# A change to a kernel

A Trainium2 kernel in raw Bass for eight cores. Each change is traced through the code before it is run; then its result is given, and at the end why.

## The inputs

From the reference program:

~~~python
D_MODEL = 1024
BATCH = 2
SEQ = 8192
DEPTH = 1
CHUNK = 64
N_LEFT_CHUNKS = 8
BAND = (N_LEFT_CHUNKS + 1) * CHUNK
MIX_WIDTH = D_MODEL
CONV_WIDTH = MIX_WIDTH // 2
ATTN_WIDTH = MIX_WIDTH - CONV_WIDTH
HEAD_DIM = 64
N_HEADS = ATTN_WIDTH // HEAD_DIM
CONV_KERNEL = 31
MAX_REL = 128
D_FF = 2816
FFN_CONV_KERNEL = 3
IN_COLS = 2 * CONV_WIDTH + 3 * ATTN_WIDTH
EPS = 1e-6
NEG_INF = -1e30
kernel_name = "chunk_causal_conformer_hybrid_block"
def setup_inputs(seed: int = 0) -> dict:
    key = jax.random.key(seed)
    ks = jax.random.split(key, 20)
    L = DEPTH
    nrm = jax.random.normal
    f32 = jnp.float32
    return {
        "x": nrm(ks[0], (BATCH, SEQ, D_MODEL), f32),
        "norm_mix_pre": 1.0 + 0.05 * nrm(ks[1], (L, D_MODEL), f32),
        "w_in": nrm(ks[2], (L, D_MODEL, IN_COLS), f32) * D_MODEL ** -0.5,
        "conv_dw_w": nrm(ks[3], (L, CONV_KERNEL, CONV_WIDTH), f32) * CONV_KERNEL ** -0.5,
        "conv_dw_b": 0.01 * nrm(ks[4], (L, CONV_WIDTH), f32),
        "conv_ln_g": 1.0 + 0.05 * nrm(ks[5], (L, CONV_WIDTH), f32),
        "conv_ln_b": 0.01 * nrm(ks[6], (L, CONV_WIDTH), f32),
        "rel_bias": 0.5 * nrm(ks[7], (L, N_HEADS, 2 * MAX_REL + 1), f32),
        "w_out": nrm(ks[8], (L, MIX_WIDTH, D_MODEL), f32) * MIX_WIDTH ** -0.5,
        "norm_mix_post": 1.0 + 0.05 * nrm(ks[9], (L, D_MODEL), f32),
        "norm_ffn_pre": 1.0 + 0.05 * nrm(ks[10], (L, D_MODEL), f32),
        "w_up": nrm(ks[11], (L, D_MODEL, 2 * D_FF), f32) * D_MODEL ** -0.5,
        "ffn_dw_w": nrm(ks[12], (L, FFN_CONV_KERNEL, 2 * D_FF), f32) * FFN_CONV_KERNEL ** -0.5,
        "ffn_dw_b": 0.01 * nrm(ks[13], (L, 2 * D_FF), f32),
        "w_down": nrm(ks[14], (L, D_FF, D_MODEL), f32) * D_FF ** -0.5,
        "norm_ffn_post": 1.0 + 0.05 * nrm(ks[15], (L, D_MODEL), f32),
    }
~~~

## The kernel

This version passes the check below. Parts that the changes do not touch are left out, as marked.

~~~python
import numpy as np
from contextlib import ExitStack
import concourse.bass as bass
import concourse.mybir as mybir
from concourse.bass_utils import run_bass_kernel_spmd
F32 = mybir.dt.float32
BF16 = mybir.dt.bfloat16
AF = mybir.ActivationFunctionType
ALU = mybir.AluOpType
D = 1024
NT = 21
NQ = 17
QC = NQ * 128
OWN = 2048
DFF = 2816
EPS = 1e-6
DEBUG = False
class Sched:
    def __init__(self, nc, es):
        self.nc = nc
        self.es = es
        self.eng = {"pe": nc.tensor, "act": nc.scalar, "dve": nc.vector,
                    "pool": nc.gpsimd, "sp": nc.sync}
        self.sem = {e: es.enter_context(nc.semaphore("s_" + e)) for e in self.eng}
        self.cnt = {e: 0 for e in self.eng}
        self.known = {e: {} for e in self.eng}
        self.res = {}
        self.dsem = {}
        self.ninst = {e: 0 for e in self.eng}
    def _need(self, e, tok, out):
        if tok is None:
            return
        sem, name, val, peng = tok
        if peng == "pe" and e == "pe":
            return
        if self.known[e].get(name, 0) >= val:
            return
        cur = out.get(name)
        if cur is None or cur[2] < val:
            out[name] = tok
    def _emit_waits(self, e, need):
        for name, tok in need.items():
            self.eng[e].wait_ge(tok[0], tok[2])
            self.known[e][name] = tok[2]
    def _deps(self, e, reads, writes):
# ... lines 46 to 57 left out
    def _record(self, tok, reads, writes):
        for r in reads:
            st = self.res.setdefault(r, {"w": None, "r": {}})
            cur = st["r"].get(tok[1])
            if cur is None or cur[2] < tok[2]:
                st["r"][tok[1]] = tok
        for w in writes:
            self.res[w] = {"w": tok, "r": {}}
    def op(self, e, fn, reads=(), writes=()):
        self._deps(e, reads, writes)
        ins = fn()
        self.cnt[e] += 1
        ins.then_inc(self.sem[e], 1)
        tok = (self.sem[e], "s_" + e, self.cnt[e], e)
        self._record(tok, reads, writes)
        self.ninst[e] += 1
        return tok
    def mm(self, fn, reads=(), writes=(), last=True):
        e = "pe"
        self._deps(e, reads, writes)
        ins = fn()
        self.ninst[e] += 1
        if last:
            self.cnt[e] += 1
            ins.then_inc(self.sem[e], 1)
            tok = (self.sem[e], "s_pe", self.cnt[e], e)
        else:
            tok = (self.sem[e], "s_pe", self.cnt[e] + 1, e)
        self._record(tok, reads, writes)
        return tok
    def dma(self, q, slot, fn, reads=(), writes=()):
        if slot not in self.dsem:
            self.dsem[slot] = [self.es.enter_context(self.nc.semaphore("d_" + slot)), 0]
        self._deps(q, reads, writes)
        inss = fn()
        if not isinstance(inss, (list, tuple)):
            inss = [inss]
        ds = self.dsem[slot]
        for ins in inss:
            ins.then_inc(ds[0], 16)
            ds[1] += 16
        tok = (ds[0], "d_" + slot, ds[1], None)
        self._record(tok, reads, writes)
        return tok
    def fence(self, engines=("pe", "act", "dve", "pool", "sp")):
        toks = []
        for f in self.eng:
            if self.cnt[f] > 0:
                toks.append((self.sem[f], "s_" + f, self.cnt[f], f))
        for slot, ds in self.dsem.items():
# ... lines 108 to 116 left out
def build_program():
    nc = bass.Bass("TRN2", target_bir_lowering=False)
    dr = lambda name, shape, dt=F32, kind="ExternalInput": nc.dram_tensor(name, shape, dt, kind=kind).ap()
# ... lines 120 to 132 left out
    out_d = dr("out", [OWN, D], F32, "ExternalOutput")
    h1s = nc.dram_tensor("h1s", [OWN, D], F32).ap()
    dbg = {}
    with ExitStack() as es:
        S = Sched(nc, es)
        big = es.enter_context(nc.sbuf_tensor("big", [128, 51200], F32))
        def view(off, shape, dt):
            n = int(np.prod(shape))
            esz = 4 if dt == F32 else 2
            nb = n * esz
            assert off % 4 == 0 and nb % 4 == 0 and off + nb <= 204800, (off, nb)
            ap = big[:, off // 4:(off + nb) // 4]
            if dt != F32:
                ap = ap.bitcast(dt)
            if len(shape) == 2:
                ap = ap.rearrange("p (a b) -> p a b", a=shape[0])
            elif len(shape) == 3:
                ap = ap.rearrange("p (a b c) -> p a b c", a=shape[0], b=shape[1])
            return ap
        def dump(name, ap, shape, dt, reads):
            if not DEBUG:
                return
            t = nc.dram_tensor("dbg_" + name, [128] + list(shape), dt, kind="ExternalOutput").ap()
            dbg[name] = t
            S.dma("sp", "dbg_" + name, lambda: nc.sync.dma_start(out=t, in_=ap), reads=reads)
# ... lines 158 to 161 left out
        gb = [view(o + i * 4096, [1024], F32) for i in range(4)]; o += 16384
        cw = view(o, [4, 31], F32); o += 496
        cvec = view(o, [4, 3], F32); o += 48
        fdw = view(o, [44, 4], F32); o += 704
        flag = view(o, [1], F32); o += 4
        stat = view(o, [448], F32); o += 1792
        nh1 = view(o, [1], F32); o += 4
        assert o <= 20480
        stat_i = [0]
        def newstat(n=1):
            i = stat_i[0]
            stat_i[0] += n
            assert stat_i[0] <= 448
            return i
# ... lines 176 to 188 left out
        R_U = 20480
        R_CAT = 53312
        R_KQV = 88128
        R_HG = 148880
        R_T = 166528
        u2T = view(R_U, [8, 2052], BF16)
# ... lines 195 to 200 left out
        def rstd_from(ssq_col, out_col, n_feat, reads):
            tmp = newstat()
            S.op("pool", lambda: nc.gpsimd.tensor_scalar(out=stat[:, tmp:tmp + 1], in0=stat[:, ssq_col:ssq_col + 1],
                                                        scalar1=1.0 / n_feat, scalar2=EPS, op0=ALU.mult, op1=ALU.add),
                 reads=reads, writes=[("st", tmp)])
            S.op("pool", lambda: nc.gpsimd.tensor_tensor(out=stat[:, out_col:out_col + 1], in0=stat[:, tmp:tmp + 1],
                                                        in1=nh1, op=ALU.pow),
                 reads=[("st", tmp), "nh"], writes=[("st", out_col)])
        def rstd_act(ssq_col, out_col, n_feat, reads):
            tmp = newstat()
            S.op("act", lambda: nc.scalar.activation(out=stat[:, tmp:tmp + 1], in_=stat[:, ssq_col:ssq_col + 1], func=AF.Ln,
                                                     scale=1.0 / n_feat, bias=EPS),
                 reads=reads, writes=[("st", tmp)])
            S.op("act", lambda: nc.scalar.activation(out=stat[:, out_col:out_col + 1], in_=stat[:, tmp:tmp + 1], func=AF.Exp,
                                                     scale=-0.5),
                 reads=[("st", tmp)], writes=[("st", out_col)])
        with ExitStack() as psA:
            PP = [psA.enter_context(nc.psum_tensor("pp%d" % i, [128, 2, 512], F32)) for i in range(3)]
            pf = [PP[i // 2][:, i % 2, :] for i in range(6)]
            ptb2 = psA.enter_context(nc.psum_tensor("ptb2", [128, 2, 1024], BF16))
            ptb = [ptb2[:, i, :] for i in range(2)]
            pfi = [0]
            def nbank():
                i = pfi[0] % 6
                pfi[0] += 1
                return i
# ... lines 227 to 236 left out
            def a1_late_setup():
                for k in range(8):
                    S.dma("pool", "w_inb%d" % k, lambda k=k: nc.gpsimd.dma_start(out=W_in[:, k, 0:1536], in_=w_in_v[:, k, 0:1536]),
                          writes=[("W_in", k, 1)])
                S.op("pool", lambda: nc.gpsimd.memset(hglu[:, :, 0:30], 0.0), writes=["hglu_pad"])
                S.op("pool", lambda: nc.gpsimd.memset(V1[:, :, :, 64:65], 1.0), writes=["V1ones"])
                S.op("pool", lambda: nc.gpsimd.tensor_scalar(out=V1[:, 0:5, :, 64:65], in0=V1[:, 0:5, :, 64:65],
                                                            scalar1=flag[:, 0:1], scalar2=1e-30, op0=ALU.mult, op1=ALU.max),
                     reads=["flag", "V1ones"], writes=["V1ones"])
# ... lines 246 to 251 left out
            def a1_dma(ti):
                gi, j, w, lastj = tile_info[ti]
                if w < 4:
                    return
                xt = xt_ring[w % 4]
                S.dma("sp", "xt%d" % (w % 4), lambda: nc.sync.dma_start(out=xt, in_=xw[w * 128:(w + 1) * 128, :]),
                      writes=[("xt", w % 4)])
            def a1_s1a(ti):
                gi, j, w, lastj = tile_info[ti]
                xt = xt_ring[w % 4]; xk = ("xt", w % 4)
                ub = ub_ring[w % 4]; ubk = ("ub", w % 4)
                c_ssq, c_r = newstat(), newstat()
                S.op("act", lambda: nc.scalar.activation(out=junk, in_=xt, func=AF.Square, accum_out=stat[:, c_ssq:c_ssq + 1]),
                     reads=[xk], writes=["junk", ("st", c_ssq)])
                rstd_from(c_ssq, c_r, D, [("st", c_ssq)])
                S.op("dve", lambda: nc.vector.scalar_tensor_tensor(out=ub, in0=xt, scalar=stat[:, c_r:c_r + 1], in1=gb[0],
                                                                   op0=ALU.mult, op1=ALU.mult),
                     reads=[xk, ("st", c_r), ("gb", 0)], writes=[ubk])
            def a1_s1b(ti):
                gi, j, w, lastj = tile_info[ti]
                ub = ub_ring[w % 4]; ubk = ("ub", w % 4)
                pt = ptb[w % 2]; ptk = ("ptb", w % 2)
                for k in range(8):
                    S.mm(lambda k=k: nc.tensor.transpose(out=pt[:, k * 128:(k + 1) * 128], in_=ub[:, k * 128:(k + 1) * 128],
                                                         identity=ident_b),
                         reads=[ubk, "ident_b"], writes=[ptk], last=(k == 7))
            def a1_s2(ti):
                gi, j, w, lastj = tile_info[ti]
                ut = uT_ring[gi % 3]
                pt = ptb[w % 2]; ptk = ("ptb", w % 2)
                S.op("act", lambda: nc.scalar.copy(out=ut[:, :, j * 128:(j + 1) * 128],
                                                   in_=pt[:, :].rearrange("p (k t) -> p k t", k=8)),
                     reads=[ptk], writes=[("uT", gi % 3)])
            def a1_proj(gi, hooks):
                t0, nt, full = groups[gi]
                N = nt * 128
# ... lines 288 to 291 left out
                def maybe_hook():
                    nblk[0] += 1
                    if hooks and nblk[0] > 2:
                        hooks.pop(0)()
                def proj_block(col0):
                    maybe_hook()
                    b = nbank()
                    for k in range(8):
                        S.mm(lambda k=k: nc.tensor.matmul(pf[b][:, :N], lhsT=W_in[:, k, col0:col0 + 128],
                                                          rhs=ut[:, k, :N], start=(k == 0), stop=(k == 7)),
                             reads=[("W_in", k, 0 if col0 >= 1536 else 1), utk], writes=[("pf", b)], last=(k == 7))
                    return b
# ... lines 304 to 390 left out
            E = view(R_T + 26624, [8, 640], BF16)
# ... lines 392 to 394 left out
            def build_E(h):
                et = etmp[h % 2]; ek = ("etmp", h % 2)
                S.dma("sp", "et%d" % (h % 2), lambda: nc.sync.dma_start(out=et, in_=biasT_d[h]), writes=[ek])
                S.op("dve", lambda: nc.vector.tensor_tensor(out=et, in0=et, in1=maskT, op=ALU.add), reads=[ek, "maskT"], writes=[ek])
                S.op("act", lambda: nc.scalar.activation(out=E[:, h, :], in_=et, func=AF.Exp), reads=[ek], writes=[("E", h)])
# ... lines 400 to 403 left out
            for gi in a2_order:
                t0, nt, full = groups[gi]
                N = nt * 128
                ct0 = (t0 - 4) * 128
                for c in range(4):
# ... lines 409 to 414 left out
                    S.op("act", lambda b=b, c=c: nc.scalar.activation(out=cf[:, c, :N], in_=pf[b][:, :N], func=AF.Identity,
                                                                      bias=cvec[:, c, 0:1], scale=1.0),
                         reads=[("pf", b), "cvec"], writes=[("cf", c)])
                    S.op("act", lambda b=b, c=c: nc.scalar.activation(out=csq[:, c, :N], in_=pf[b][:, :N], func=AF.Square,
                                                                      bias=cvec[:, c, 0:1], scale=1.0),
                         reads=[("pf", b), "cvec"], writes=[("csq", c)])
                    S.op("dve", lambda c=c: nc.vector.tensor_copy(out=cb[:, c, :N], in_=cf[:, c, :N]),
                         reads=[("cf", c)], writes=[("cb", c)])
                    if e_pending:
                        build_E(e_pending.pop(0))
                b1 = nbank()
                for c in range(4):
                    S.mm(lambda c=c, b1=b1: nc.tensor.matmul(pf[b1][:, :N], lhsT=ones_b, rhs=cb[:, c, :N], start=(c == 0), stop=(c == 3)),
                         reads=["ones_b", ("cb", c)], writes=[("pf", b1)], last=(c == 3))
                b2 = nbank()
                for c in range(4):
                    S.mm(lambda c=c, b2=b2: nc.tensor.matmul(pf[b2][:, :N], lhsT=ones_b, rhs=csq[:, c, :N], start=(c == 0), stop=(c == 3)),
                         reads=["ones_b", ("csq", c)], writes=[("pf", b2)], last=(c == 3))
                S.op("act", lambda b1=b1: nc.scalar.mul(out=mean[:, :N], in_=pf[b1][:, :N], mul=1.0 / 512), reads=[("pf", b1)], writes=["mean"])
                S.op("dve", lambda: nc.vector.tensor_tensor(out=var[:, :N], in0=mean[:, :N], in1=mean[:, :N], op=ALU.mult),
                     reads=["mean"], writes=["var", "rstdv"])
                S.op("dve", lambda b2=b2: nc.vector.scalar_tensor_tensor(out=var[:, :N], in0=pf[b2][:, :N], scalar=1.0 / 512, in1=var[:, :N],
                                                                         op0=ALU.mult, op1=ALU.subtract),
                     reads=[("pf", b2), "var"], writes=["var"])
                S.op("dve", lambda: nc.vector.tensor_scalar(out=var[:, :N], in0=var[:, :N], scalar1=0.0, scalar2=EPS, op0=ALU.max, op1=ALU.add),
                     reads=["var"], writes=["var"])
                S.op("act", lambda: nc.scalar.activation(out=var[:, :N], in_=var[:, :N], func=AF.Ln), reads=["var"], writes=["var"])
                S.op("act", lambda: nc.scalar.activation(out=rstdv[:, :N], in_=var[:, :N], func=AF.Exp, scale=-0.5),
                     reads=["var"], writes=["var", "rstdv"])
                def norm_block(c, N=N, ct0=ct0, gi=gi):
                    z = zt[c % 2]; zk = ("zt", c % 2)
                    S.op("pool", lambda: nc.gpsimd.tensor_tensor(out=z[:, :N], in0=cf[:, c, :N], in1=mean[:, :N], op=ALU.subtract),
                         reads=[("cf", c), "mean"], writes=[zk])
                    S.op("dve", lambda: nc.vector.tensor_tensor(out=z[:, :N], in0=z[:, :N], in1=rstdv[:, :N], op=ALU.mult),
                         reads=[zk, "rstdv"], writes=[zk])
                    S.op("act", lambda: nc.scalar.activation(out=conv_outT[:, c, ct0:ct0 + N], in_=z[:, :N], func=AF.Silu,
                                                             scale=cvec[:, c, 1:2], bias=cvec[:, c, 2:3]),
                         reads=[zk, "cvec"], writes=[("coT", c, gi)])
                if gi == a2_order[-1]:
                    a3_hooks.append(lambda f=norm_block: [f(c) for c in range(4)])
                else:
                    for c in range(4):
                        norm_block(c)
# ... lines 458 to 468 left out
            def load_wout():
                if wout_loaded[0]:
                    return
                wout_loaded[0] = True
                for k in range(8):
                    S.dma("pool", "w_out%d" % k, lambda k=k: nc.gpsimd.dma_start(out=W_out[:, k, :], in_=w_out_v[:, k, :]),
                          writes=[("W_out", k)] + a2_keys)
            obank = [ptb[i][:, :].bitcast(F32) for i in range(2)]
            LA = 2
            QL = 32
            S.op("pool", lambda: nc.gpsimd.memset(attn_outT[:, :, 0:128 - QL], 0.0), writes=[("aoT", 4, "pad")])
            for gi, (n0, nt, full) in enumerate(groups):
                if not full:
                    continue
                if n0 == 4 and nt == 1:
                    kts = [4, 3, 2, 1, 0]
                    for hp in range(4):
# ... lines 486 to 489 left out
                        for hh in range(2):
                            p0 = hh * 64
                            for j, kt in enumerate(kts):
                                S.mm(lambda hh=hh, p0=p0, j=j, kt=kt: nc.tensor.matmul(
                                    pp[:, hh, j * QL:(j + 1) * QL], lhsT=kT[p0:p0 + 64, hp, kt * 128:(kt + 1) * 128],
                                    rhs=qT[p0:p0 + 64, hp, 128 - QL:128], start=(j == 0), stop=(j == 4), skip_group_check=True),
                                     reads=[("kT", hp, g) for g in range(6)] + [("qT", hp, g) for g in range(1, 6)],
                                     writes=ppk, last=(hh == 1 and j == 4))
                        S.op("act", lambda: nc.scalar.activation(out=pT[:, :, 0:5 * QL], in_=pp[:, :, 0:5 * QL], func=AF.Exp),
                             reads=ppk, writes=[pk])
                        ev = E[:, 2 * hp:2 * hp + 2, :].rearrange("p h (j x) -> p h j x", x=128)[:, :, :, 128 - QL:128]
                        S.op("dve", lambda: nc.vector.tensor_tensor(
                            out=pT[:, :, 0:5 * QL].rearrange("p h (j x) -> p h j x", x=QL),
                            in0=pT[:, :, 0:5 * QL].rearrange("p h (j x) -> p h j x", x=QL), in1=ev, op=ALU.mult),
                             reads=[pk, ("E", 2 * hp), ("E", 2 * hp + 1)], writes=[pk])
                        for hh in range(2):
                            h = 2 * hp + hh
                            for j, kt in enumerate(kts):
                                S.mm(lambda hh=hh, h=h, j=j, kt=kt: nc.tensor.matmul(
                                    obank[hh][0:QL, 0:65], lhsT=pT[:, hh, j * QL:(j + 1) * QL], rhs=V1[:, kt, h, :],
                                    start=(j == 0), stop=(j == 4), skip_group_check=True),
                                     reads=[pk, ("V1", kt), "V1ones"], writes=[("ptb", hh)], last=(j == 4))
                            rd = rden[0:QL, hh * 4:hh * 4 + 1]
                            rk = ("rden", hh)
                            S.op("dve", lambda hh=hh, rd=rd: nc.vector.reciprocal(out=rd, in_=obank[hh][0:QL, 64:65]),
                                 reads=[("ptb", hh)], writes=[rk])
                            S.op("dve", lambda hh=hh, rd=rd, h=h: nc.vector.tensor_tensor(
                                out=attn_tok[0:QL, 0, h * 64:(h + 1) * 64], in0=obank[hh][0:QL, 0:64],
                                in1=rd.to_broadcast([QL, 64]), op=ALU.mult),
                                 reads=[("ptb", hh), rk], writes=[("atok", h)])
                    pt = ptb[0]; ptk = ("ptb", 0)
                    for c in range(4):
                        S.mm(lambda c=c: nc.tensor.transpose(out=pt[:, c * QL:(c + 1) * QL], in_=attn_tok[0:QL, 0, c * 128:(c + 1) * 128],
                                                             identity=ident_b[0:QL, 0:QL]),
                             reads=[("atok", h_) for h_ in range(8)] + ["ident_b"], writes=[ptk], last=(c == 3))
                    S.op("act", lambda: nc.scalar.copy(out=attn_outT[:, :, 128 - QL:128],
                                                       in_=pt[:, 0:4 * QL].rearrange("p (c t) -> p c t", c=4)),
                         reads=[ptk, ("aoT", 4, "pad")], writes=[("aoT", 4)])
                    continue
                n1 = n0 + nt - 1
                steps = [(hp, kt) for hp in range(4) for kt in range(n0 - 4, n1 + 1)]
                info = {}
                def emit_score(si):
# ... lines 533 to 536 left out
                    for hh in range(2):
                        p0 = hh * 64
                        S.mm(lambda hh=hh, p0=p0: nc.tensor.matmul(pp[:, hh, :Nq], lhsT=kT[p0:p0 + 64, hp, kt * 128:(kt + 1) * 128],
                                                                   rhs=qT[p0:p0 + 64, hp, (a - 4) * 128:(bq - 3) * 128],
                                                                   start=True, stop=True),
                             reads=[("kT", hp, g) for g in range(6)] + [("qT", hp, g) for g in range(1, 6)],
                             writes=[("pf", 2 * (si % 3)), ("pf", 2 * (si % 3) + 1)], last=(hh == 1))
                    info[si] = (a, bq, Nq)
                for si in range(min(LA, len(steps))):
                    emit_score(si)
                for si, (hp, kt) in enumerate(steps):
                    if si + LA < len(steps):
                        emit_score(si + LA)
                    a, bq, Nq = info[si]
                    if a3_hooks and si >= 2:
                        a3_hooks.pop(0)()
                    elif not a3_hooks:
# ... lines 554 to 556 left out
                    pT = pT_ring[si % 3]; pk = ("pT", si % 3)
                    S.op("act", lambda: nc.scalar.activation(out=pT[:, :, :Nq], in_=pp[:, :, :Nq], func=AF.Exp),
                         reads=ppk, writes=[pk])
                    S.op("dve", lambda: nc.vector.tensor_tensor(out=pT[:, :, :Nq], in0=pT[:, :, :Nq],
                                                                in1=E[:, 2 * hp:2 * hp + 2, (a - kt) * 128:(bq - kt + 1) * 128], op=ALU.mult),
                         reads=[pk, ("E", 2 * hp), ("E", 2 * hp + 1)], writes=[pk])
                    for hh in range(2):
                        h = 2 * hp + hh
                        for n in range(a, bq + 1):
                            first = (kt == n0 - 4 and n == a)
                            lastmm = (kt == n1 and n == bq)
                            S.mm(lambda n=n, first=first, lastmm=lastmm, hh=hh, h=h: nc.tensor.matmul(
                                obank[hh][:, (n - n0) * 65:(n - n0) * 65 + 65], lhsT=pT[:, hh, (n - a) * 128:(n - a + 1) * 128],
                                rhs=V1[:, kt, h, :], start=first, stop=lastmm, skip_group_check=True),
                                 reads=[pk, ("V1", kt), "V1ones"], writes=[("ptb", hh)], last=(n == bq))
                    if kt == n1:
                        ov2 = ptb2[:, :, :].bitcast(F32)[:, :, 0:nt * 65].rearrange("p h (n d) -> p h n d", n=nt)
                        rd2 = rden[:, 0:8].rearrange("p (h n) -> p h n", h=2)[:, :, 0:nt]
                        S.op("dve", lambda: nc.vector.reciprocal(out=rd2.unsqueeze(3), in_=ov2[:, :, :, 64:65]),
                             reads=[("ptb", 0), ("ptb", 1)], writes=["rden2"])
                        S.op("dve", lambda: nc.vector.tensor_tensor(
                            out=attn_tok[:, 0:nt, 2 * hp * 64:(2 * hp + 2) * 64].rearrange("p n (h d) -> p h n d", h=2),
                            in0=ov2[:, :, :, 0:64], in1=rd2.unsqueeze(3).to_broadcast([128, 2, nt, 64]), op=ALU.mult),
                             reads=[("ptb", 0), ("ptb", 1), "rden2"], writes=[("atok", 2 * hp), ("atok", 2 * hp + 1)])
                for n in range(n0, n1 + 1):
                    pt = ptb[n % 2]; ptk = ("ptb", n % 2)
                    for c in range(4):
                        S.mm(lambda c=c, n=n, pt=pt: nc.tensor.transpose(out=pt[:, c * 128:(c + 1) * 128],
                                                                         in_=attn_tok[:, n - n0, c * 128:(c + 1) * 128], identity=ident_b),
                             reads=[("atok", h_) for h_ in range(8)] + ["ident_b"], writes=[ptk], last=(c == 3))
                    S.op("dve", lambda n=n, pt=pt: nc.vector.tensor_copy(out=attn_outT[:, :, (n - 4) * 128:(n - 3) * 128],
                                                                         in_=pt[:, 0:512].rearrange("p (c t) -> p c t", c=4)),
                         reads=[ptk], writes=[("aoT", n)])
            dump("aoT", attn_outT, [4, QC], BF16, [("aoT", n) for n in range(4, NT)])
            S.fence()
            for i in range(1, 4):
                S.dma("act", "c_g%d" % i, lambda i=i: nc.scalar.dma_start(out=gb[i], in_=gvec_d[i:i + 1, :].partition_broadcast(128)),
                      writes=[("gb", i)])
            xt_ring = [view(R_KQV + 16384 + i * 4096, [1024], F32) for i in range(3)]
            h1_ring = [view(R_KQV + 28672 + i * 4096, [1024], F32) for i in range(4)]
            ub_ring = [view(R_KQV + 45056 + i * 2048, [1024], BF16) for i in range(2)]
            junk = view(R_KQV + 49152, [1024], BF16)
            S.op("pool", lambda: nc.gpsimd.memset(u2T[:, :, 2050:2052], 0.0), writes=["u2T_pad"])
            O_WD = R_CAT
            O_ACT = O_WD + 45056
            O_WR = O_ACT + 45232
            NRING = 8
            PF = 6
            wring = [view(O_WR + i * 2048, [8, 128], BF16) for i in range(NRING)]
            w_up_v = w_up_d.rearrange("(k p) c -> p k c", p=128)
            seq = []
            for H in range(2):
                for j in range(22):
                    seq.append((H, j, 0))
                    seq.append((H, j, 1))
            def load_wup(si):
                H, j, isval = seq[si]
                cbk = (22 + j) if isval else j
                slot = si % NRING
                S.dma("pool", "wup%d" % slot, lambda: nc.gpsimd.dma_start(out=wring[slot], in_=w_up_v[:, :, cbk * 128:(cbk + 1) * 128]),
                      writes=[("wring", slot)])
            for si in range(PF):
                load_wup(si)
            def a4_s0(i):
                w = i + 4
                xt = xt_ring[i % 3]
                S.dma("sp", "xt4%d" % (i % 3), lambda: nc.sync.dma_start(out=xt, in_=xw[w * 128:(w + 1) * 128, :]),
                      writes=[("xt4", i % 3)])
                pp = PP[i % 3]
                for half in range(2):
                    for k in range(8):
                        src = conv_outT if k < 4 else attn_outT
                        S.mm(lambda k=k, half=half, src=src: nc.tensor.matmul(
                            pp[:, half, :], lhsT=src[:, k % 4, i * 128:(i + 1) * 128],
                            rhs=W_out[:, k, half * 512:(half + 1) * 512], start=(k == 0), stop=(k == 7)),
                             reads=[("W_out", k)] + ([("coT", k, g) for g in range(1, 6)] if k < 4 else [("aoT", w), ("aoT", 4, "pad")]),
                             writes=[("pf", 2 * (i % 3) + half)], last=(k == 7))
            def a4_s1(i):
                pp = PP[i % 3]
                xt = xt_ring[i % 3]; xk = ("xt4", i % 3)
                h1 = h1_ring[i % 4]; hk = ("h1", i % 4)
                c_sum, c_r = newstat(), newstat()
                S.op("act", lambda: nc.scalar.activation(out=junk.rearrange("p (a b) -> p a b", a=2), in_=pp[:, :, :], func=AF.Square,
                                                         accum_out=stat[:, c_sum:c_sum + 1]),
                     reads=[("pf", 2 * (i % 3)), ("pf", 2 * (i % 3) + 1)], writes=["junk4", ("st", c_sum)])
                rstd_act(c_sum, c_r, D, [("st", c_sum)])
                for half in range(2):
                    S.op("dve", lambda half=half: nc.vector.scalar_tensor_tensor(
                        out=h1[:, half * 512:(half + 1) * 512], in0=pp[:, half, :], scalar=stat[:, c_r:c_r + 1],
                        in1=gb[1][:, half * 512:(half + 1) * 512], op0=ALU.mult, op1=ALU.mult),
                         reads=[("pf", 2 * (i % 3) + half), ("st", c_r), ("gb", 1)], writes=[hk])
                S.op("dve", lambda: nc.vector.tensor_tensor(out=h1, in0=h1, in1=xt, op=ALU.add),
                     reads=[hk, xk], writes=[hk])
            def a4_s2(i):
                h1 = h1_ring[i % 4]; hk = ("h1", i % 4)
                ub = ub_ring[i % 2]; ubk = ("ub4", i % 2)
                if i >= 1:
                    S.dma("sp", "h1w%d" % (i % 4), lambda: nc.sync.dma_start(out=h1s[(i - 1) * 128:i * 128, :], in_=h1),
                          reads=[hk], writes=[("h1s", i - 1)])
                c2, c2r = newstat(), newstat()
                S.op("act", lambda: nc.scalar.activation(out=junk, in_=h1, func=AF.Square, accum_out=stat[:, c2:c2 + 1]),
                     reads=[hk], writes=["junk4", ("st", c2)])
                rstd_act(c2, c2r, D, [("st", c2)])
                S.op("dve", lambda: nc.vector.scalar_tensor_tensor(out=ub, in0=h1, scalar=stat[:, c2r:c2r + 1], in1=gb[2],
                                                                   op0=ALU.mult, op1=ALU.mult),
                     reads=[hk, ("st", c2r), ("gb", 2)], writes=[ubk])
            def a4_s2b(i):
                ub = ub_ring[i % 2]; ubk = ("ub4", i % 2)
                pt = ptb[i % 2]; ptk = ("ptb", i % 2)
                for k in range(8):
                    S.mm(lambda k=k: nc.tensor.transpose(out=pt[:, k * 128:(k + 1) * 128], in_=ub[:, k * 128:(k + 1) * 128],
                                                         identity=ident_b),
                         reads=[ubk, "ident_b"], writes=[ptk], last=(k == 7))
            def a4_s3(i):
                pt = ptb[i % 2]; ptk = ("ptb", i % 2)
                ptv = pt[:, :].rearrange("p (k t) -> p k t", k=8)
                if i >= 1:
                    S.op("act", lambda: nc.scalar.copy(out=u2T[:, :, 2 + (i - 1) * 128:2 + i * 128], in_=ptv),
                         reads=[ptk], writes=[("u2T", i)])
                else:
                    S.op("act", lambda: nc.scalar.activation(out=u2T[:, :, 0:2], in_=ptv[:, :, 126:128], func=AF.Identity,
                                                             scale=flag[:, 0:1]),
                         reads=[ptk, "flag"], writes=[("u2T", 0)])
            for t in range(NQ + 5):
                if 0 <= t - 5 < NQ:
                    a4_s3(t - 5)
                if 0 <= t - 4 < NQ:
                    a4_s2b(t - 4)
                if 0 <= t - 3 < NQ:
                    a4_s2(t - 3)
                if 0 <= t - 1 < NQ:
                    a4_s1(t - 1)
                if t < NQ:
                    a4_s0(t)
            dump("u2T", u2T, [8, 2052], BF16, [("u2T", i) for i in range(NQ)] + ["u2T_pad"])
            S.fence()
        with ExitStack() as psB:
            PU = [psB.enter_context(nc.psum_tensor("pu%d" % i, [128, 3, 512], F32)) for i in range(2)]
            PD = psB.enter_context(nc.psum_tensor("pd", [128, 1024], F32))
            o = R_CAT
            W_down = view(o, [22, 1024], BF16); o += 45056
            act = view(o, [22, 1028], BF16); o += 45232
            assert o == O_WR
            o += NRING * 2048
            tA = [view(o + i * 4104, [3, 342], F32) for i in range(3)]; o += 3 * 4104
            tB = [view(o, [3, 342], F32)]; o += 4104
            h1r = [view(o + i * 4096, [1024], F32) for i in range(2)]; o += 8192
            ot = [view(o + i * 4096, [1024], F32) for i in range(2)]; o += 8192
            junk = view(o, [1024], BF16); o += 2048
            xsb = [view(o + i * 4128, [3, 344], F32) for i in range(2)]; o += 2 * 4128
            assert o <= 204800, o
            w_down_v = w_down_d.rearrange("(f p) c -> p f c", p=128)
            def emit_wdown(H):
                b0 = 1024 * H
                for i in range(8):
                    tile = H * 8 + i
                    if i % 2 == 0:
                        pdv, pdk = PD[:, :], "PD"
                    else:
                        pdv, pdk = PU[1][:, 0:2, :].rearrange("p a b -> p (a b)"), ("PU", 1)
                    for half in range(2):
                        for f in range(22):
                            S.mm(lambda f=f, half=half, i=i: nc.tensor.matmul(
                                pdv[:, half * 512:(half + 1) * 512], lhsT=act[:, f, i * 128:(i + 1) * 128],
                                rhs=W_down[:, f, half * 512:(half + 1) * 512], start=(f == 0), stop=(f == 21)),
                                 reads=[("act", f), ("W_down", f)], writes=[pdk], last=(f == 21))
                    hr = h1r[tile % 2]; hrk = ("h1r", tile % 2)
                    S.dma("sp", "h1r%d" % (tile % 2), lambda tile=tile, hr=hr: nc.sync.dma_start(out=hr, in_=h1s[tile * 128:(tile + 1) * 128, :]),
                          reads=[("h1s", tile)], writes=[hrk])
                    c_s, c_r = newstat(), newstat()
                    S.op("act", lambda c_s=c_s: nc.scalar.activation(out=junk, in_=pdv, func=AF.Square, accum_out=stat[:, c_s:c_s + 1]),
                         reads=[pdk], writes=["junkB", ("st", c_s)])
                    rstd_from(c_s, c_r, D, [("st", c_s)])
                    oo = ot[tile % 2]; ok = ("ot", tile % 2)
                    S.op("dve", lambda oo=oo, c_r=c_r: nc.vector.scalar_tensor_tensor(out=oo, in0=pdv, scalar=stat[:, c_r:c_r + 1], in1=gb[3],
                                                                                     op0=ALU.mult, op1=ALU.mult),
                         reads=[pdk, ("st", c_r), ("gb", 3)], writes=[ok])
                    S.op("dve", lambda oo=oo, hr=hr: nc.vector.tensor_tensor(out=oo, in0=oo, in1=hr, op=ALU.add),
                         reads=[ok, hrk], writes=[ok])
                    S.dma("sp", "ow%d" % (tile % 2), lambda tile=tile, oo=oo: nc.sync.dma_start(out=out_d[tile * 128:(tile + 1) * 128, :], in_=oo),
                          reads=[ok], writes=[("out", tile)])
            pending_tail = [None]
            for si, (H, j, isval) in enumerate(seq):
                if si + PF < len(seq):
                    load_wup(si + PF)
                if si < 22:
                    S.dma("pool", "w_down%d" % si, lambda f=si: nc.gpsimd.dma_start(out=W_down[:, f, :], in_=w_down_v[:, f, :]),
                          writes=[("W_down", si)])
                b0 = 1024 * H
                cbk = (22 + j) if isval else j
                slot = si % NRING
                pu = PU[si % 2]; puk = ("PU", si % 2)
                for k in range(8):
                    for v in range(3):
                        S.mm(lambda k=k, v=v, pu=pu: nc.tensor.matmul(pu[:, v, 0:344], lhsT=wring[slot][:, k, :],
                                                                      rhs=u2T[:, k, b0 + 342 * v:b0 + 342 * v + 344],
                                                                      start=(k == 0), stop=(k == 7)),
                             reads=[("wring", slot)] + [("u2T", i_) for i_ in range(NQ)] + ["u2T_pad"],
                             writes=[puk], last=(k == 7 and v == 2))
                ta = tA[si % 3]; tak = ("tA", si % 3)
                tb = tB[0]; tbk = ("tB", 0)
                xs = xsb[si % 2]; xsk = ("xs", si % 2)
                S.op("act", lambda: nc.scalar.copy(out=xs, in_=pu[:, :, 0:344]), reads=[puk], writes=[xsk])
                S.op("act", lambda: nc.scalar.activation(out=ta, in_=pu[:, :, 2:344], func=AF.Identity,
                                                         scale=fdw[:, cbk, 2:3], bias=fdw[:, cbk, 3:4]),
                     reads=[puk, "fdw"], writes=[tak])
                S.op("dve", lambda: nc.vector.scalar_tensor_tensor(out=tb, in0=xs[:, :, 1:343], scalar=fdw[:, cbk, 1:2],
                                                                   in1=ta, op0=ALU.mult, op1=ALU.add),
                     reads=[xsk, "fdw", tak], writes=[tbk])
                S.op("dve", lambda: nc.vector.scalar_tensor_tensor(out=ta, in0=xs[:, :, 0:342], scalar=fdw[:, cbk, 0:1],
                                                                   in1=tb, op0=ALU.mult, op1=ALU.add),
                     reads=[xsk, "fdw", tbk], writes=[tak])
                av = act[:, j, 0:1026].rearrange("p (v m) -> p v m", v=3)
                if pending_tail[0] is not None:
                    pending_tail[0]()
                if not isval:
                    def tail(av=av, ta=ta, tak=tak, j=j):
                        S.op("act", lambda: nc.scalar.activation(out=av, in_=ta, func=AF.Gelu_apprx_tanh),
                             reads=[tak], writes=[("act", j)])
                else:
                    def tail(av=av, ta=ta, tak=tak, j=j):
                        S.op("dve", lambda: nc.vector.tensor_tensor(out=av, in0=av, in1=ta, op=ALU.mult),
                             reads=[tak, ("act", j)], writes=[("act", j)])
                pending_tail[0] = tail
                if j == 21 and isval:
                    pending_tail[0]()
                    pending_tail[0] = None
                    emit_wdown(H)
            for slot, ds in S.dsem.items():
                if slot.startswith("ow") or slot.startswith("dbg_"):
                    nc.sync.wait_ge(ds[0], ds[1])
        build_program.ninst = dict(S.ninst)
    return nc, dbg
_CACHE = {}
def _prep_shared(inp):
    f32 = np.float32
    rel = np.asarray(inp["rel_bias"], f32)[0]
    ki = np.arange(128)[:, None]
    qi = np.arange(640)[None, :]
    idx = np.clip(qi - ki, -128, 128) + 128
    biasT = np.ascontiguousarray(rel[:, idx])
    dc = qi // 64 - ki // 64
    maskT = np.where((dc >= 0) & (dc <= 8), 0.0, -30000.0).astype(f32)
    cw = np.ascontiguousarray(np.asarray(inp["conv_dw_w"], f32)[0].T.reshape(4, 128, 31).transpose(1, 0, 2)).reshape(128, 124)
    cv = np.stack([np.asarray(inp["conv_dw_b"], f32)[0], np.asarray(inp["conv_ln_g"], f32)[0],
                   np.asarray(inp["conv_ln_b"], f32)[0]])
    cvec = np.ascontiguousarray(cv.reshape(3, 4, 128).transpose(2, 1, 0)).reshape(128, 12)
    fd = np.concatenate([np.asarray(inp["ffn_dw_w"], f32)[0], np.asarray(inp["ffn_dw_b"], f32)], axis=0)
    fdw = np.ascontiguousarray(fd.reshape(4, 44, 128).transpose(2, 1, 0)).reshape(128, 176)
    gvec = np.ascontiguousarray(np.concatenate([np.asarray(inp[k], f32) for k in
                                                ("norm_mix_pre", "norm_mix_post", "norm_ffn_pre", "norm_ffn_post")], axis=0))
    return {
        "w_in": np.ascontiguousarray(np.asarray(inp["w_in"], f32)[0]),
        "w_out": np.ascontiguousarray(np.asarray(inp["w_out"], f32)[0]),
        "w_up": np.ascontiguousarray(np.asarray(inp["w_up"], f32)[0]),
        "w_down": np.ascontiguousarray(np.asarray(inp["w_down"], f32)[0]),
        "gvec": gvec, "cw": cw, "cvec": cvec, "fdw": fdw, "biasT": biasT, "maskT": maskT,
        "ident": np.eye(128, dtype=f32),
    }
def kernel(**inputs):
# ... lines 817 to 819 left out
    for c in range(8):
# ... lines 821 to 826 left out
        m["xw"] = xwin
        m["flag"] = np.full((128, 1), 1.0 if s > 0 else 0.0, np.float32)
        in_maps.append(m)
    if "nc" not in _CACHE:
# ... lines 831 to 840 left out
~~~

## The check

Each version is built for the chip and then run in the instruction-level simulator with its race detector on. The run must end, and the outputs must be finite and agree with the reference within bounds. A version can fail by a data race, a semaphore race, a deadlock, NaN or inf, wrong values, a read of memory that it has not written, or a refusal by the build. The simulator fills memory that was never written with NaN and refuses most reads of bytes that still belong to an earlier tile.

## Change 1, to the kernel above

~~~diff
--- before.py
+++ after.py
@@ -599,7 +599,7 @@
             S.op("pool", lambda: nc.gpsimd.memset(u2T[:, :, 2050:2052], 0.0), writes=["u2T_pad"])
             O_WD = R_CAT
             O_ACT = O_WD + 45056
-            O_WR = O_ACT + 45232
+            O_WR = O_ACT + 45056
             NRING = 8
             PF = 6
             wring = [view(O_WR + i * 2048, [8, 128], BF16) for i in range(NRING)]
@@ -695,15 +695,15 @@
             PD = psB.enter_context(nc.psum_tensor("pd", [128, 1024], F32))
             o = R_CAT
             W_down = view(o, [22, 1024], BF16); o += 45056
-            act = view(o, [22, 1028], BF16); o += 45232
+            act = view(o, [22, 1024], BF16); o += 45056
             assert o == O_WR
             o += NRING * 2048
-            tA = [view(o + i * 4104, [3, 342], F32) for i in range(3)]; o += 3 * 4104
-            tB = [view(o, [3, 342], F32)]; o += 4104
+            tA = [view(o + i * 4104, [1026], F32) for i in range(3)]; o += 3 * 4104
+            tB = [view(o, [1024], F32)]; o += 4096
             h1r = [view(o + i * 4096, [1024], F32) for i in range(2)]; o += 8192
             ot = [view(o + i * 4096, [1024], F32) for i in range(2)]; o += 8192
             junk = view(o, [1024], BF16); o += 2048
-            xsb = [view(o + i * 4128, [3, 344], F32) for i in range(2)]; o += 2 * 4128
+            xsb = [view(o + i * 4104, [1026], F32) for i in range(2)]; o += 2 * 4104
             assert o <= 204800, o
             w_down_v = w_down_d.rearrange("(f p) c -> p f c", p=128)
             def emit_wdown(H):
@@ -713,28 +713,57 @@
                     if i % 2 == 0:
                         pdv, pdk = PD[:, :], "PD"
                     else:
-                        pdv, pdk = PU[1][:, 0:2, :].rearrange("p a b -> p (a b)"), ("PU", 1)
-                    for half in range(2):
-                        for f in range(22):
-                            S.mm(lambda f=f, half=half, i=i: nc.tensor.matmul(
-                                pdv[:, half * 512:(half + 1) * 512], lhsT=act[:, f, i * 128:(i + 1) * 128],
-                                rhs=W_down[:, f, half * 512:(half + 1) * 512], start=(f == 0), stop=(f == 21)),
-                                 reads=[("act", f), ("W_down", f)], writes=[pdk], last=(f == 21))
+                        pdv, pdk = PU[1][:, 0:2, :].rearrange("p a b -> p (a b)"), "PU1"
+                    order = [(half, f) for f in range(22) for half in range(2)] if i == 0 else \
+                        [(half, f) for half in range(2) for f in range(22)]
+                    for half, f in order:
+                        S.mm(lambda f=f, half=half, i=i: nc.tensor.matmul(
+                            pdv[:, half * 512:(half + 1) * 512], lhsT=act[:, f, i * 128:(i + 1) * 128],
+                            rhs=W_down[:, f, half * 512:(half + 1) * 512], start=(f == 0), stop=(f == 21)),
+                             reads=[("act", f), ("W_down", f)], writes=[(pdk, half)], last=(f == 21))
                     hr = h1r[tile % 2]; hrk = ("h1r", tile % 2)
                     S.dma("sp", "h1r%d" % (tile % 2), lambda tile=tile, hr=hr: nc.sync.dma_start(out=hr, in_=h1s[tile * 128:(tile + 1) * 128, :]),
                           reads=[("h1s", tile)], writes=[hrk])
+                    oo = ot[tile % 2]; ok = ("ot", tile % 2)
+                    if tile == 15:
+                        emit_last(pdv, pdk, hr, hrk, oo, ok)
+                        continue
                     c_s, c_r = newstat(), newstat()
                     S.op("act", lambda c_s=c_s: nc.scalar.activation(out=junk, in_=pdv, func=AF.Square, accum_out=stat[:, c_s:c_s + 1]),
-                         reads=[pdk], writes=["junkB", ("st", c_s)])
+                         reads=[(pdk, 0), (pdk, 1)], writes=["junkB", ("st", c_s)])
                     rstd_from(c_s, c_r, D, [("st", c_s)])
-                    oo = ot[tile % 2]; ok = ("ot", tile % 2)
                     S.op("dve", lambda oo=oo, c_r=c_r: nc.vector.scalar_tensor_tensor(out=oo, in0=pdv, scalar=stat[:, c_r:c_r + 1], in1=gb[3],
                                                                                      op0=ALU.mult, op1=ALU.mult),
-                         reads=[pdk, ("st", c_r), ("gb", 3)], writes=[ok])
+                         reads=[(pdk, 0), (pdk, 1), ("st", c_r), ("gb", 3)], writes=[ok])
                     S.op("dve", lambda oo=oo, hr=hr: nc.vector.tensor_tensor(out=oo, in0=oo, in1=hr, op=ALU.add),
                          reads=[ok, hrk], writes=[ok])
                     S.dma("sp", "ow%d" % (tile % 2), lambda tile=tile, oo=oo: nc.sync.dma_start(out=out_d[tile * 128:(tile + 1) * 128, :], in_=oo),
                           reads=[ok], writes=[("out", tile)])
+            def emit_last(pdv, pdk, hr, hrk, oo, ok):
+                cs = [newstat(), newstat()]
+                t0, t1, c_r = newstat(), newstat(), newstat()
+                hs = [slice(0, 512), slice(512, 1024)]
+                for h_ in range(2):
+                    S.op("act", lambda h_=h_: nc.scalar.activation(out=junk[:, hs[h_]], in_=pdv[:, hs[h_]], func=AF.Square,
+                                                                   accum_out=stat[:, cs[h_]:cs[h_] + 1]),
+                         reads=[(pdk, h_)], writes=["junkB", ("st", cs[h_])])
+                    S.op("dve", lambda h_=h_: nc.vector.tensor_tensor(out=oo[:, hs[h_]], in0=pdv[:, hs[h_]], in1=gb[3][:, hs[h_]], op=ALU.mult),
+                         reads=[(pdk, h_), ("gb", 3)], writes=[ok, ("ol", h_)])
+                S.op("pool", lambda: nc.gpsimd.tensor_scalar(out=stat[:, t0:t0 + 1], in0=stat[:, cs[0]:cs[0] + 1],
+                                                            scalar1=1.0 / D, scalar2=EPS, op0=ALU.mult, op1=ALU.add),
+                     reads=[("st", cs[0])], writes=[("st", t0)])
+                S.op("dve", lambda: nc.vector.tensor_scalar(out=stat[:, t1:t1 + 1], in0=stat[:, cs[1]:cs[1] + 1],
+                                                            scalar1=1.0 / D, scalar2=stat[:, t0:t0 + 1], op0=ALU.mult, op1=ALU.add),
+                     reads=[("st", cs[1]), ("st", t0)], writes=[("st", t1)])
+                S.op("pool", lambda: nc.gpsimd.tensor_tensor(out=stat[:, c_r:c_r + 1], in0=stat[:, t1:t1 + 1], in1=nh1, op=ALU.pow),
+                     reads=[("st", t1), "nh"], writes=[("st", c_r)])
+                for h_ in range(2):
+                    S.op("dve", lambda h_=h_: nc.vector.scalar_tensor_tensor(out=oo[:, hs[h_]], in0=oo[:, hs[h_]], scalar=stat[:, c_r:c_r + 1],
+                                                                             in1=hr[:, hs[h_]], op0=ALU.mult, op1=ALU.add),
+                         reads=[("ol", h_), ("st", c_r), hrk], writes=[("ol", h_)])
+                    eng, q = ((nc.sync, "sp"), (nc.scalar, "act"))[h_]
+                    S.dma(q, "owl%d" % h_, lambda h_=h_, eng=eng: eng.dma_start(out=out_d[15 * 128:16 * 128, hs[h_]], in_=oo[:, hs[h_]]),
+                          reads=[("ol", h_)], writes=[("outl", h_)])
             pending_tail = [None]
             for si, (H, j, isval) in enumerate(seq):
                 if si + PF < len(seq):
@@ -745,37 +774,38 @@
                 b0 = 1024 * H
                 cbk = (22 + j) if isval else j
                 slot = si % NRING
-                pu = PU[si % 2]; puk = ("PU", si % 2)
+                pu = PU[si % 2]; pukn = "PU%d" % (si % 2)
+                pukk = [(pukn, v) for v in range(3)]
                 for k in range(8):
                     for v in range(3):
-                        S.mm(lambda k=k, v=v, pu=pu: nc.tensor.matmul(pu[:, v, 0:344], lhsT=wring[slot][:, k, :],
-                                                                      rhs=u2T[:, k, b0 + 342 * v:b0 + 342 * v + 344],
+                        S.mm(lambda k=k, v=v, pu=pu: nc.tensor.matmul(pu[:, v, 0:342], lhsT=wring[slot][:, k, :],
+                                                                      rhs=u2T[:, k, b0 + 342 * v:b0 + 342 * v + 342],
                                                                       start=(k == 0), stop=(k == 7)),
                              reads=[("wring", slot)] + [("u2T", i_) for i_ in range(NQ)] + ["u2T_pad"],
-                             writes=[puk], last=(k == 7 and v == 2))
+                             writes=[(pukn, v)], last=(k == 7 and v == 2))
                 ta = tA[si % 3]; tak = ("tA", si % 3)
                 tb = tB[0]; tbk = ("tB", 0)
                 xs = xsb[si % 2]; xsk = ("xs", si % 2)
-                S.op("act", lambda: nc.scalar.copy(out=xs, in_=pu[:, :, 0:344]), reads=[puk], writes=[xsk])
-                S.op("act", lambda: nc.scalar.activation(out=ta, in_=pu[:, :, 2:344], func=AF.Identity,
+                S.op("act", lambda: nc.scalar.copy(out=xs.rearrange("p (v m) -> p v m", v=3), in_=pu[:, :, 0:342]), reads=pukk, writes=[xsk])
+                S.op("act", lambda: nc.scalar.activation(out=ta.rearrange("p (v m) -> p v m", v=3), in_=pu[:, :, 0:342], func=AF.Identity,
                                                          scale=fdw[:, cbk, 2:3], bias=fdw[:, cbk, 3:4]),
-                     reads=[puk, "fdw"], writes=[tak])
-                S.op("dve", lambda: nc.vector.scalar_tensor_tensor(out=tb, in0=xs[:, :, 1:343], scalar=fdw[:, cbk, 1:2],
-                                                                   in1=ta, op0=ALU.mult, op1=ALU.add),
+                     reads=pukk + ["fdw"], writes=[tak])
+                S.op("dve", lambda: nc.vector.scalar_tensor_tensor(out=tb, in0=xs[:, 1:1025], scalar=fdw[:, cbk, 1:2],
+                                                                   in1=ta[:, 2:1026], op0=ALU.mult, op1=ALU.add),
                      reads=[xsk, "fdw", tak], writes=[tbk])
-                S.op("dve", lambda: nc.vector.scalar_tensor_tensor(out=ta, in0=xs[:, :, 0:342], scalar=fdw[:, cbk, 0:1],
+                S.op("dve", lambda: nc.vector.scalar_tensor_tensor(out=ta[:, 2:1026], in0=xs[:, 0:1024], scalar=fdw[:, cbk, 0:1],
                                                                    in1=tb, op0=ALU.mult, op1=ALU.add),
                      reads=[xsk, "fdw", tbk], writes=[tak])
-                av = act[:, j, 0:1026].rearrange("p (v m) -> p v m", v=3)
+                av = act[:, j, :]
                 if pending_tail[0] is not None:
                     pending_tail[0]()
                 if not isval:
                     def tail(av=av, ta=ta, tak=tak, j=j):
-                        S.op("act", lambda: nc.scalar.activation(out=av, in_=ta, func=AF.Gelu_apprx_tanh),
+                        S.op("act", lambda: nc.scalar.activation(out=av, in_=ta[:, 2:1026], func=AF.Gelu_apprx_tanh),
                              reads=[tak], writes=[("act", j)])
                 else:
                     def tail(av=av, ta=ta, tak=tak, j=j):
-                        S.op("dve", lambda: nc.vector.tensor_tensor(out=av, in0=av, in1=ta, op=ALU.mult),
+                        S.op("dve", lambda: nc.vector.tensor_tensor(out=av, in0=av, in1=ta[:, 2:1026], op=ALU.mult),
                              reads=[tak, ("act", j)], writes=[("act", j)])
                 pending_tail[0] = tail
                 if j == 21 and isval:
~~~

### Trace

1. The diff, hunk by hunk.
- Hunk 1: `O_WR` moves down 176 bytes; `wring` (8 slots of 2048 bytes) moves with it.
- Hunk 2: `act` becomes [22, 1024]; `tA` and `xsb` become flat [1026]; `tB` becomes [1024].
- Hunk 3: down-projection keys become `(pdk, half)` with `pdk` "PD" or "PU1"; tile i == 0 interleaves the halves; tile 15 goes to the new `emit_last` (ACT Square, DVE multiply, pool and DVE statistics, stores on new semaphores "owl0", "owl1").
- Hunk 4: up-projection matmuls write 342 columns per bank; keys become `(pukn, v)`; the three-tap convolution runs on flat rows.

2. Layout. O_WD = 53312, O_ACT = 98368, O_WR = 143424. In phase B, `o` = 53312 + 45056 + 45056 = 143424, so `assert o == O_WR` holds. Adding 16384 + 12312 + 4096 + 8192 + 8192 + 2048 + 8208 gives 202856, under 204800. Each [1026] fp32 view is 4104 bytes, equal to its stride.

3. Does the moved `wring` land on live phase-A4 buffers? It spans 143424 to 159808; slots 0 to 5 are loaded before the A4 loop. The highest printed A4 view is `junk` at 88128 + 49152 = 137280, ending at 139328. `S.fence()` precedes the loads. The views of `W_out`, `conv_outT` and `attn_outT` are left out. Against the printed views there are 4096 bytes of clearance.

4. Statistic columns. `emit_last` takes 2 + 3 = 5 columns. The path it replaces took 2 plus 1 in `rstd_from`. Printed users: 21·3 + 17·6 + 15·3 + 5 = 215, far below 448.

5. Up-projection indices. For H = 0, v = 0, 1, 2 read `u2T` columns 0:342, 342:684, 684:1026. For H = 1 the last read is 1708:2050; columns 0:2 come from `a4_s3(0)` and 2:2050 from i = 1..16. Flat `xs[c]` is the projection of column b0 + c, and `ta[c]` = w2·x[c] + bias. Then `tb[m]` = w1·x[m+1] + ta[m+2], and `ta[m+2]` = w0·x[m] + tb[m], for m = 0..1023. Token m sits at column m + 2, so the taps match the causal filter. All 1026 elements of `xs` and `ta` are written before these reads, and `act[:, j, :]` is written whole.

6. Up-projection keys. Trip si = 0 writes ("PU0", 0..2), si = 1 writes ("PU1", 0..2), and both ACT reads list `pukk`. Trip si = 2 writes PU0 again against the recorded ACT reads. At si = 43, PU1 is read by ACT; tile i = 1 then writes `(pdk, half)` = ("PU1", 0) and ("PU1", 1), the same tuples, for banks 0 and 1 of `PU[1]`. At si = 45 the writes of ("PU1", 0..1) meet tile 7's readers under those keys too. The renaming is consistent on both sides. Within the up-projection trips only ACT reads `pu`, so no second engine reads those banks there.

7. Interleaved order for i = 0. The sequence is (0,0), (1,0), (0,1) … (0,21), (1,21). `PD` is 1024 fp32, so each half is one 2 KiB bank, and each `start` clears only its own bank's bits. Matmuls with `last=False` record `cnt + 1`, which (0,21) raises. That token undercounts nothing: (1,21) has `last=(f == 21)` true and records the next value for ("PD", 1), ("act", 21) and ("W_down", 21). The Trainium skill, "TensorE: Matmul & The Clock Gate", states that matmuls start and end in program order, so the increment on (0,21) covers (1,20).

8. Tiles 0 to 14. ACT Square reads both halves; the DVE `scalar_tensor_tensor` also reads them but lists `("st", c_r)`, which descends from the Square through two pool ops. The two engines are therefore serialized on those banks by that chain.

9. `emit_last` operands. Each DVE op has at most one PSUM input; pool touches only `stat` and `nh1` in SBUF. The result is t1 = cs1/D + cs0/D + EPS, then `pow` with `nh1`, then (pdv·gb3)·rstd + hr, the same formula as the other tiles. Every `stat` column is written before it is read, under its own key.

10. `oo` in `emit_last`. Tile 15 uses `ot[1]`, last read by tile 13's store on "ow1". `writes=[ok, ("ol", h_)]` puts the first multiply behind that store. The final ops read ("ol", h_), `c_r` and `hrk`; each store reads its own ("ol", h_). "owl0" and "owl1" start with "ow", so the closing `wait_ge` loop includes them, at 16 each.

11. PSUM access in `emit_last`. Tile 15 has i = 7, so `pdv` is banks 0 and 1 of `PU[1]`. For h_ = 0:
- ACT: `in_=pdv[:, hs[h_]]`, `reads=[(pdk, h_)]`, writes "junkB" and ("st", cs[0]).
- DVE: `in0=pdv[:, hs[h_]]`, `reads=[(pdk, h_), ("gb", 3)]`, writes `ok` and ("ol", 0).
Both read all 128 partitions and all 512 columns of one bank. Is either ordered behind the other? The DVE op names none of ACT's written keys, and ACT names none of DVE's. The only common key is ("PU1", 0), a read on both sides. `_record` files readers per semaphore name under `st["r"]` and leaves `st["w"]` at the PE token. The body of `_deps` is left out; the printed key lists hold no write that links the two.

12. Does another path link them? ACT's earlier dependence is "junkB", written by tile 14's Square on ACT. DVE's are tile 13's store and its own earlier ops. Neither passes through tile 15's Square. Both are released by the same PE value, the increment on matmul (half 0, f = 21). For h_ = 1 the pattern repeats on bank 1 with the increment on (half 1, f = 21). There the engines have sat idle through 22 matmuls, so they start together. The `("st", c_r)` link of step 8 now appears only on the later ops, which read SBUF.

13. Is read against read a fault? The Trainium skill, "PSUM — Partial Sum Buffer", states that two different engines on one bank and quadrant at once raise the collision error, ScalarE read with VectorE read included, and that colliding readers mostly receive wrong data. The pair in step 11 is exactly that case. PE writing bank 1 while bank 0 is read concerns different banks and is allowed.

14. Weighing. Layout, indices, key renaming, the interleaved order and the stores all close. One fault stands: the unordered ACT and DVE reads of the same bank of `PU[1]` in `emit_last`, on both halves, missing a wait on every schedule. No space or operand refusal precedes it, and wrong values would only be its consequence. The forecast is failure by a PSUM bank conflict at tile 15; a pass would need an ordering of readers that the printed lines do not supply.

Verdict before the run: it fails with a data race (chance of passing: 24 in 100).

### Result

The version failed with a data race.

~~~text
PsumBankConflict: PSUM bank conflict (core 0): DVE READ(pu1) and the earlier Activation READ(pu1) both use PSUM bank 3, partitions 0-31, and nothing orders them: the earlier instruction is Activation instruction #668 and engine DVE is only synchronized with Activation instructions through #667.
Prior Instruction I-10903 : ACT Activation out=[dt.bfloat16@big_set+96300:[[102400, 128], [1, 512]], dt.float32@big_set+4875:[[51200, 128], [1, 1]]] in=[dt.float32@pu1_set:[[1536, 128], [1, 512]], 0, 1, 0] func=ActivationFunctionType.Square  update:S[s_act]++1
Current Instruction I-10906 : DVE TensorTensor out=[dt.float32@big_set+47126:[[51200, 128], [1, 512]]] in=[dt.float32@pu1_set:[[1536, 128], [1, 512]], dt.float32@big_set+3328:[[51200, 128], [1, 512]]] op=AluOpType.mult  update:S[s_dve]++1
~~~

## Trying a fix

Steps 11 and 12 found this. Activation #668 (I-10903) is the `h_` = 0 Square, I-10906 the DVE multiply, and bank 3 is bank 0 of `pu1`. DVE knows ACT only through #667. Reading `("st", cs[h_])` in the multiply orders both halves.

~~~diff
--- before.py
+++ after.py
@@ -749,5 +749,5 @@
                          reads=[(pdk, h_)], writes=["junkB", ("st", cs[h_])])
                     S.op("dve", lambda h_=h_: nc.vector.tensor_tensor(out=oo[:, hs[h_]], in0=pdv[:, hs[h_]], in1=gb[3][:, hs[h_]], op=ALU.mult),
-                         reads=[(pdk, h_), ("gb", 3)], writes=[ok, ("ol", h_)])
+                         reads=[(pdk, h_), ("gb", 3), ("st", cs[h_])], writes=[ok, ("ol", h_)])
                 S.op("pool", lambda: nc.gpsimd.tensor_scalar(out=stat[:, t0:t0 + 1], in0=stat[:, cs[0]:cs[0] + 1],
                                                             scalar1=1.0 / D, scalar2=EPS, op0=ALU.mult, op1=ALU.add),
~~~

Each Square writes `("st", cs[h_])`, so the multiply on that half now waits for the Square's own count on `s_act`, on both banks. No cycle arises, since no Square depends on a multiply. No semaphore, space or operand is added. What remains is a fault in the final statistics, stores or values that the stop at tile 15 hid; the indices and formula of the trace make that unlikely. Chance of passing: 92 in 100.

The patched version passed the check.

The patched version passed, though it was not run on a chip. The run confirms that the added read ends the reported conflict and that no fault the simulator finds lay behind it. The half-1 conflict was never reported by itself, so its need for the order rests on the code. The patch cures the fault. It gives up the overlap of the Square and the multiply on one half; the change's split by halves stays.

## Why change 1 failed

The rule comes from the message and from the Trainium skill, "PSUM — Partial Sum Buffer", which agree: two engines on one bank and quadrant must be ordered, read against read included.

Before the change, the DVE op of this tile in `emit_wdown` read `("st", c_r)`, which descends from the Square through `rstd_from`. `emit_last` applies that factor later, in SBUF, and so lost the link.

By that skill page a chip is harmed when the reads overlap: status 1004 and mostly wrong read data (not run).

The trace in hindsight. Step 11 decided it, and step 13 supplied the rule. Step 12 goes wrong in "the engines have sat idle through 22 matmuls": the increment on (half 0, f = 21) releases the h_ = 0 Square and multiply, which may run during the half-1 matmuls, so "they start together" was a guess. Steps 3 and 11 rested on left-out lines. The message settles the doubt about `_deps`: readers of one key are not ordered. The patched version's pass shows no simulator fault from the moved `wring`. Step 4's count holds: `stat` begins at element 4665, and 4875 is column 210 = 63 + 102 + 45.

To carry over. When a change removes or postpones a dependency that ordered two engines' accesses to one PSUM bank and quadrant, such as the scalar that the DVE op here took from ACT's Square, check that the accesses are still ordered. A shared read key orders each behind the matmul, not one behind the other.
